# A change to a kernel

A Trainium2 kernel in Tile. Each change is traced through the code before it is run; then its result is given, and at the end why.

## The inputs

From the reference program:

~~~python
D_MODEL = 1024
BATCH = 1
SEQ = 2048
DEPTH = 1
D_SSM = D_MODEL
SSM_HEAD_DIM = 64
SSM_HEADS = D_SSM // SSM_HEAD_DIM
SSM_GROUPS = 2
SSM_STATE = 128
CONV_WIDTH = 5
CHUNK = 128
D_XBC = D_SSM + 2 * SSM_GROUPS * SSM_STATE
ATTN_HEAD_DIM = 64
ATTN_HEADS = D_MODEL // ATTN_HEAD_DIM
ATTN_KV_HEADS = 4
D_ATTN = ATTN_HEADS * ATTN_HEAD_DIM
D_KV = ATTN_KV_HEADS * ATTN_HEAD_DIM
WINDOW = 128
BLOCK = 128
D_MIX = D_SSM + D_ATTN
D_FF = 4 * D_MODEL
EPS = 1e-6
IN_SIZES = (D_SSM, D_XBC, 2 * SSM_HEADS, D_ATTN, D_KV, D_KV)
D_IN = sum(IN_SIZES)
IN_OFFSETS = tuple(int(o) for o in np.cumsum(IN_SIZES)[:-1])
kernel_name = "hybrid_ssd_swa_encoder_layer"
_drawn_inputs = setup_inputs
def setup_inputs(seed: int = 0) -> dict:
    key = jax.random.key(seed)
    ks = jax.random.split(key, 18)
    f32 = jnp.float32
    nrm = lambda k, shape, scale: jax.random.normal(k, shape, f32) * scale
    gain = lambda k, shape: 1.0 + 0.05 * jax.random.normal(k, shape, f32)
    dt0 = jnp.exp(jax.random.uniform(ks[5], (DEPTH, 2, SSM_HEADS), f32,
                                     jnp.log(1e-3), jnp.log(1e-1)))
    dt_bias = dt0 + jnp.log(-jnp.expm1(-dt0))
    a_log = jnp.log(jax.random.uniform(ks[6], (DEPTH, 2, SSM_HEADS), f32, 1.0, 16.0))
    return {
        "x": nrm(ks[0], (BATCH, SEQ, D_MODEL), 1.0),
        "norm_mix_pre": gain(ks[1], (DEPTH, D_MODEL)),
        "w_in": nrm(ks[2], (DEPTH, D_MODEL, D_IN), D_MODEL ** -0.5),
        "conv_w": nrm(ks[3], (DEPTH, CONV_WIDTH, D_XBC), CONV_WIDTH ** -0.5),
        "conv_b": nrm(ks[4], (DEPTH, D_XBC), 0.01),
        "dt_bias": dt_bias,
        "a_log": a_log,
        "d_skip": gain(ks[7], (DEPTH, SSM_HEADS)),
        "ssm_norm": gain(ks[8], (DEPTH, D_SSM)),
        "attn_sink": nrm(ks[9], (DEPTH, ATTN_HEADS), 0.5),
        "w_out": nrm(ks[10], (DEPTH, D_MIX, D_MODEL), D_MIX ** -0.5),
        "norm_mix_post": gain(ks[11], (DEPTH, D_MODEL)),
        "norm_mlp_pre": gain(ks[12], (DEPTH, D_MODEL)),
        "w_up": nrm(ks[13], (DEPTH, D_MODEL, D_FF), D_MODEL ** -0.5),
        "w_down": nrm(ks[14], (DEPTH, D_FF, D_MODEL), D_FF ** -0.5),
        "norm_mlp_post": gain(ks[15], (DEPTH, D_MODEL)),
    }
def setup_inputs(seed=0):
    import zlib
    import numpy as np
    out = dict(_drawn_inputs(seed))
    spreads = {}
    factors = {'conv_b': 4.877, 'd_skip': 3.48, 'attn_sink': 8.0}
    for name, (base, spread) in spreads.items():
        noise = np.random.default_rng([zlib.crc32(name.encode()), seed]).standard_normal(out[name].shape)
        drawn = base * np.exp(spread * noise) if base else spread * noise
        out[name] = __import__('jax').numpy.asarray(drawn.astype(out[name].dtype))
    for name, factor in factors.items():
        out[name] = (out[name] * factor).astype(out[name].dtype)
    return out
~~~

## The kernel

This version passes the check below. Parts that the changes do not touch are left out, as marked.

~~~python
from contextlib import ExitStack
import numpy as np
import concourse.bass as bass
import concourse.tile as tile
from concourse import mybir
F32 = mybir.dt.float32
F32R = mybir.dt.float32r
AF = mybir.ActivationFunctionType
ALU = mybir.AluOpType
PSUM = bass.MemoryType.PSUM
DRAM = bass.MemoryType.DRAM
P = 128
D = 1024
T = 2048
TH = 1024
TB = 512
H = 16
NCH = T // P
EPS = 1e-6
# ... lines 20 to 25 stand in the diff
        self.ctx, self.tc, self.nc, self.a, self.out = ctx, tc, tc.nc, a, out
# ... lines 27 to 35 stand in the diff
        self.d_k = d("dk", [2, 256, T])
        self.d_v = d("dv", [NCH, P, 512])
        self.d_z = d("dz", [8, P, T])
        self.d_xh = d("dxh", [12, P, 130])
        self.d_x = d("dx", [NCH, P, D])
        self.d_bt = d("dbt", [NCH, P, 256])
        self.d_bc = d("dbc", [4, P, T])
        self.d_sm = d("dsm", [NCH, P, 288])
        self.d_pb = d("dpb", [NCH, P, D])
# ... lines 45 to 92 stand in the diff
        self.nc.scalar.copy(hi, src)
        self.nc.vector.tensor_sub(lo, src, hi.bitcast(F32))
    def wchunk(self, src):
        raw = self.wp.tile([P, 4, P], F32, tag="wr", name="wr", bufs=3)
        self.nc.sync.dma_start(raw, src)
        w = self.wp.tile([P, 2, 4, P], F32R, tag="ws", name="ws", bufs=4)
        self.split(w[:, 0], w[:, 1], raw)
        return w
    def gemm(self, srcs, acts, evict):
        nc = self.nc
        ws = [self.wchunk(s) for s in srcs]
        nk = 4 * len(ws)
        for b in range(len(acts[0])):
            ps = self.pg.tile([P, TB], F32, tag="g", name="psg")
            for k in range(nk):
                w, s = ws[k // 4], acts[k][b]
                nc.tensor.matmul(ps, w[:, 0, k % 4], s[:, 0], start=k == 0, stop=False)
# ... lines 110 to 157 stand in the diff
        for kc in range(2):
            raw = pool.tile([P, 4, 288], F32, tag="cv", name="dtvr", bufs=6)
            nc.sync.dma_start(raw, a["w_dtv"][kc])
            hi = pool.tile([P, 4, 288], F32R, tag="cv", name="dtvh", bufs=6)
            lo = pool.tile([P, 4, 288], F32R, tag="cv", name="dtvl", bufs=6)
            self.split(hi, lo, raw)
            whi.append(hi)
            wlo.append(lo)
        sm = lambda n: pool.tile([P, 8, 32], F32, tag=n, name=n, bufs=1)
        raw = sm("dtraw")
# ... lines 168 to 178 left out
            v = pool.tile([P, 4, 2, 64], F32R, tag="st", name="vst")
# ... lines 180 to 202 left out
        for c0 in (0, 4):
# ... lines 204 to 221 left out
    def proj_k(self, pool, hf, h):
        nc, a = self.nc, self.a
        for j in range(2):
            def ev(ps, b):
                t0 = hf * TH + b * TB
                hi = pool.tile([P, TB], F32R, tag="st", name="khi")
                lo = pool.tile([P, TB], F32R, tag="st", name="klo")
                self.split(hi, lo, ps)
                nc.sync.dma_start(self.d_k[0, j * P:(j + 1) * P, t0:t0 + TB], hi.bitcast(F32))
                nc.sync.dma_start(self.d_k[1, j * P:(j + 1) * P, t0:t0 + TB], lo.bitcast(F32))
            self.gemm([a["w_in"][28 + j, kc] for kc in range(2)], h, ev)
            yield
    def proj_q(self, pool, hf, h):
        nc, a = self.nc, self.a
        for j in range(8):
            def ev(ps, b):
                t0 = hf * TH + b * TB
                hi = pool.tile([P, TB], F32R, tag="st", name="qhi")
                lo = pool.tile([P, TB], F32R, tag="st", name="qlo")
                sc = self.qs[:, j:j + 1]
                nc.scalar.activation(hi, ps, AF.Copy, scale=sc)
                nc.vector.scalar_tensor_tensor(lo, ps, sc, hi.bitcast(F32), ALU.mult, ALU.subtract)
                nc.sync.dma_start(self.d_q[0, j * P:(j + 1) * P, t0:t0 + TB], hi.bitcast(F32))
# ... lines 245 to 256 stand in the diff
            yield
    def proj_xbc(self, pool, hf, h):
        nc, a = self.nc, self.a
        for j in range(12):
            raw = pool.tile([P, 1156], F32, tag="cv", name="craw", bufs=6)
            if hf:
                n, s0, c0, nch = 896, 126, 9, 7
                nc.vector.memset(raw[:, 1024:1026], 0.0)
            else:
                n, s0, c0, nch = 1152, 0, 0, 9
# ... lines 267 to 287 left out
                    st = pool.tile([P, TB], F32, tag="st", name="xst")
# ... lines 289 to 294 left out
            yield
    def carry_step(self, carry, ps, g, td, first):
        nc = self.nc
        c = carry[:, g * 512:(g + 1) * 512]
        if first:
            nc.vector.tensor_copy(c, ps)
            return
        cv = c.rearrange("p (h d) -> p h d", d=64)
        nc.gpsimd.tensor_mul(cv, cv, td[:, g * 8:(g + 1) * 8, None].broadcast_to([P, 8, 64]))
# ... lines 304 to 310 stand in the diff
    def ssd_back(self, pool):
        nc = self.nc
        carry = pool.tile([P, D], F32, tag="carry", name="carry_b", bufs=1)
        for c in range(NCH - 1, 0, -1):
            X = pool.tile([P, D], F32, tag="X", name="Xb")
            nc.sync.dma_start(X, self.d_x[c])
            bt = pool.tile([P, 256], F32, tag="bt", name="btb")
            nc.sync.dma_start(bt, self.d_bt[c])
            sm = pool.tile([P, 288], F32, tag="sm", name="smb")
            nc.sync.dma_start(sm, self.d_sm[c])
            for g in range(2):
                xw = self.wx(pool, X, sm[:, 48:64], g)
                ps = self.ps("psb")
                nc.tensor.matmul(ps, bt[:, g * P:(g + 1) * P], xw, start=True, stop=True)
# ... lines 325 to 395 stand in the diff
                nc.gpsimd.tensor_mul(v3(y), v3(X[:, gs]), hb(self.dsk))
                nc.vector.tensor_add(y, y, pdiag)
                for ok, state, o in ((c > 0, carry, 0), (c < NCH - 1, None, 16)):
                    if not ok:
                        continue
                    po = self.ps("pso")
# ... lines 402 to 408 stand in the diff
                    nc.tensor.matmul(ps, bt[:, g * P:(g + 1) * P], xw, start=True, stop=True)
                    self.carry_step(carry, ps, g, sm[:, 64:80], c == 0)
                yield
                sz = pool.tile([P, 4, P], F32, tag="sz", name="sz")
                nc.sync.dma_start(sz, self.d_z[4 * g:4 * g + 4, :, c * P:(c + 1) * P].rearrange("j p t -> p j t"))
                pt = self.ps("pst")
                for i in range(4):
# ... lines 416 to 421 stand in the diff
        for n in blocks:
            kb0, kb1 = max(n - 1, 0), min(n + 1, NCH - 1) + 1
            nk = kb1 - kb0
            W = nk * P
            bias = self.bias[:, (kb0 - n + 1) * P:(kb0 - n + 1) * P + W]
            for g in range(4):
                kt = []
# ... lines 429 to 442 left out
                for r in range(4):
# ... lines 444 to 451 left out
                    p4.append(p)
                hs = slice(g * 4, g * 4 + 4)
                nc.vector.tensor_mul(m[:, 0], m[:, 0], self.hc[:, 0, hs])
                nc.vector.tensor_add(m[:, 1], m[:, 0], self.sink[:, hs])
                nc.scalar.activation(m[:, 1], m[:, 1], AF.Exp)
                for r in range(4):
                    hd = g * 4 + r
                    nc.scalar.activation(p4[r][:, :W], p4[r][:, :W], AF.Exp, bias=m[:, 0, r:r + 1],
                                         scale=float(np.float32(SLOPES[hd])), accum_out=m[:, 2, r:r + 1])
# ... lines 461 to 467 stand in the diff
                    pt = self.ps("pspt")
                    for r in range(4):
                        nc.tensor.transpose(pt[:, r * P:(r + 1) * P], p4[r][:, kb * P:(kb + 1) * P], self.ident)
                    hl = pool.tile([P, 2, TB], F32R, tag="pt", name="pt")
# ... lines 472 to 478 stand in the diff
                for rr in range(2):
                    nc.sync.dma_start(
# ... lines 481 to 546 stand in the diff
                    nc.vector.tensor_sub(s[:, 1], t, s[:, 0].bitcast(F32))
                    sl.append(s)
# ... lines 549 to 628 stand in the diff
    tri = np.stack([s <= l, s >= l, s > l, s < l], 1).astype(f)
    mask = np.stack([np.where(s <= l, 0, NEG), np.where(s >= l, 0, NEG)], 1).astype(f)
    q, k = np.arange(P)[:, None], np.arange(3 * P)[None, :]
    dist = np.abs(k - P - q)
    bias = np.where(dist <= P, -dist, NEG).astype(f)
    p = np.arange(P)
    row = np.zeros((P, 19), f)
    row[:, 0] = np.where(p % 32 >= 16, -1, 0)
    row[:, 1] = (p % 64 < 32)
    row[:, 2] = (p % 64 >= 32)
    row[:, 3:] = (p[:, None] % 16) == np.arange(16)[None, :]
    sl = np.array(SLOPES, f)
    qs = np.zeros((P, 8), f)
    for j in range(8):
# ... lines 643 to 650 stand in the diff
def _arrays(x, norm_mix_pre, w_in, conv_w, conv_b, dt_bias, a_log, d_skip, ssm_norm,
            attn_sink, w_out, norm_mix_post, norm_mlp_pre, w_up, w_down, norm_mlp_post):
# ... lines 653 to 675 stand in the diff
         for n, v in arrays.items()}
    out = nc.dram_tensor("out_dram", (8, P, T), F32, kind="ExternalOutput").ap()
    with tile.TileContext(nc) as tc:
        layer(tc, a, out)
def kernel(**inputs):
    import concourse.bacc as _bacc
    from concourse.bass_utils import run_bass_kernel_spmd as _run
# ... lines 683 to 688 left out
~~~

## The check

Each version is built for the chip and then run in the instruction-level simulator with its race detector on. The run must end, and the outputs must be finite and agree with the reference within bounds. A version can fail by a data race, a semaphore race, a deadlock, NaN or inf, wrong values, a read of memory that it has not written, or a refusal by the build. The simulator fills memory that was never written with NaN and refuses most reads of bytes that still belong to an earlier tile. Tile gives a tile its slot at its first write; tiles of one tag take their slots in the order in which the code first writes them, while other ready work may be reordered; a deadlock over slots is found when the kernel is built.

## Change 1, to the kernel above

~~~diff
--- before.py
+++ after.py
@@ -20,6 +20,9 @@
 NEG = -1e30
 LN_SCALE = 2.0 ** -44
 LN_BIAS = -22.0 * float(np.log(2.0))
+VECS = ("norm_mix_pre", "ssm_norm", "norm_mix_post", "norm_mlp_pre", "norm_mlp_post")
+PACK = (("ident", 128), ("tri", 512), ("bias", 384), ("row", 19), ("qs", 8), ("head", 32), ("conv_w", 60), ("conv_b", 12))
+NPACK = sum(w for _, w in PACK)
 SLOPES = [2.0 ** (-8.0 * (h + 1) / H) for h in range(H)]
 class Layer:
     def __init__(self, ctx, tc, a, out):
@@ -27,9 +30,10 @@
         nc = self.nc
         self.cp = ctx.enter_context(tc.tile_pool(name="const", bufs=1))
         self.wp = ctx.enter_context(tc.tile_pool(name="wts", bufs=1))
-        self.ap_ = ctx.enter_context(tc.tile_pool(name="act", bufs=21))
-        self.pg = ctx.enter_context(tc.tile_pool(name="psg", bufs=3, space=PSUM))
-        self.psd = ctx.enter_context(tc.tile_pool(name="pss", bufs=5, space=PSUM))
+        self.ap_ = ctx.enter_context(tc.tile_pool(name="act", bufs=16))
+        self.tp = ctx.enter_context(tc.tile_pool(name="tmp", bufs=3))
+        self.pg = ctx.enter_context(tc.tile_pool(name="psg", bufs=2, space=PSUM))
+        self.psd = ctx.enter_context(tc.tile_pool(name="pss", bufs=6, space=PSUM))
         dp = ctx.enter_context(tc.tile_pool(name="scr", bufs=1, space=DRAM))
         d = lambda n, s: dp.tile(s, F32, tag=n, name=n)
         self.d_q = d("dq", [2, D, T])
@@ -45,48 +49,58 @@
         self.d_g = d("dg", [8, P, T])
         self.d_y = d("dy", [8, P, T])
         self.d_x2 = d("dx2", [8, P, T])
-        self.consts()
-    def consts(self):
-        nc, a = self.nc, self.a
-        def c(name, shape, src=None):
-            t = self.cp.tile(shape, F32, tag=name, name=name)
-            nc.sync.dma_start(t, a[name] if src is None else src)
-            return t
-        def r(name, src):
-            t = self.cp.tile(list(src.shape), F32R, tag=name, name=name)
-            nc.vector.tensor_copy(t, src)
-            return t
-        self.vec = {n: c(n, [P, 8]) for n in
-                    ("norm_mix_pre", "ssm_norm", "norm_mix_post", "norm_mlp_pre", "norm_mlp_post")}
+        self.d_h = d("dh", [8, P, 2, 2, TB])
+        self.d_mix = d("dmix", [8, P, T])
+        self.d_rr = d("drr", [P, T])
+        self.d_xs = d("dxs", [P, T])
+        self.d_gs = d("dgs", [P, T])
+    def consts_first(self):
+        nc, a = self.nc, self.a
+        v = self.cp.tile([P, 5, 8], F32, tag="vec", name="vec")
+        nc.sync.dma_start(v, a["c_vec"])
+        self.vec = {n: v[:, i] for i, n in enumerate(VECS)}
         self.eps = self.cp.tile([P, 2], F32, tag="eps", name="eps")
         nc.vector.memset(self.eps[:, 0:1], EPS * LN_SCALE)
         nc.vector.memset(self.eps[:, 1:2], LN_BIAS)
         self.ones = self.cp.tile([P, P], F32, tag="ones", name="ones")
         nc.vector.memset(self.ones, 1.0)
-        self.ident = c("c_ident", [P, P])
-        tri = c("c_tri", [P, 4, P])
+    def consts(self):
+        nc, a = self.nc, self.a
+        pk = self.cp.tile([P, NPACK], F32, tag="pack", name="pack")
+        nc.sync.dma_start(pk, a["c_pack"])
+        o = 0
+        v = {}
+        for n, w in PACK:
+            v[n] = pk[:, o:o + w]
+            o += w
+        self.ident = v["ident"]
+        tri = v["tri"].rearrange("p (a l) -> p a l", a=4)
         self.LE, self.GE, self.GT, self.LT = (tri[:, i] for i in range(4))
+        self.bias, self.rowc, self.qs = v["bias"], v["row"], v["qs"]
+        self.hc = v["head"].rearrange("p (a h) -> p a h", a=2)
+        self.cw = v["conv_w"].rearrange("p (j k) -> p j k", k=5)
+        self.cb = v["conv_b"]
         msk = self.wp.tile([P, 4, P], F32, tag="wr", name="msk", bufs=3)[:, :2]
         nc.sync.dma_start(msk, a["c_mask"])
-        self.identr = r("identr", self.ident)
-        self.maskr = r("maskr", msk)
-        self.bias = c("c_bias", [P, 384])
-        self.rowc = c("c_row", [P, 19])
-        self.qs = c("c_qs", [P, 8])
-        self.hc = c("c_head", [P, 2, H])
-        self.cw = c("conv_w", [P, 12, 5])
-        self.cb = c("conv_b", [P, 12])
-        bc = lambda n, w: c(n, [P, w], a[n].broadcast_to([P, w]))
-        self.dtb = bc("dt_bias", 32)
-        self.A = bc("a_log", 32)
-        self.dsk = bc("d_skip", H)
-        self.sink = bc("attn_sink", H)
+        self.identr = self.cp.tile([P, P], F32R, tag="identr", name="identr")
+        nc.vector.tensor_copy(self.identr, self.ident)
+        self.maskr = self.cp.tile([P, 2, P], F32R, tag="maskr", name="maskr")
+        nc.vector.tensor_copy(self.maskr, msk)
+        hp = self.cp.tile([P, 96], F32, tag="hp", name="hp")
+        nc.sync.dma_start(hp, a["c_hp"].broadcast_to([P, 96]))
+        self.dtb, self.A, self.dsk, self.sink = hp[:, 0:32], hp[:, 32:64], hp[:, 64:80], hp[:, 80:96]
         nc.scalar.activation(self.A, self.A, AF.Exp)
         nc.vector.tensor_scalar(self.A, self.A, -1.0, None, ALU.mult)
         self.sinks = self.cp.tile([P, H], F32, tag="sinks", name="sinks")
         nc.vector.tensor_mul(self.sinks, self.sink, self.hc[:, 1])
     def ps(self, name="pss"):
         return self.psd.tile([P, TB], F32, tag="s", name=name)
+    def ld(self, name):
+        return self.tp.tile([P, TB], F32, tag="ld", name=name)
+    def gld(self, src):
+        t = self.tp.tile([P, TB], F32, tag="gl", name="gld")
+        self.nc.sync.dma_start(t, src)
+        return t
     def slot(self, name="slot"):
         return self.ap_.tile([P, 2, TB], F32R, tag="a", name=name)
     def split(self, hi, lo, src):
@@ -110,48 +124,66 @@
                 nc.tensor.matmul(ps, w[:, 0, k % 4], s[:, 1], start=False, stop=False)
                 nc.tensor.matmul(ps, w[:, 1, k % 4], s[:, 0], start=False, stop=k == nk - 1)
             evict(ps, b)
-    def sumsq(self, pool, srcs):
+    def sqacc(self, srcs):
         nc = self.nc
         acc = None
         for s in srcs:
-            t = pool.tile([P, TB], F32, tag="nt", name="sq")
+            t = self.tp.tile([P, TB], F32, tag="nt", bufs=4, name="sq")
             nc.scalar.activation(t, s, AF.Square)
             if acc is None:
                 acc = t
             else:
                 nc.vector.tensor_add(acc, acc, t)
+        return acc
+    def sumsq(self, srcs):
+        return self.bsum(self.sqacc(srcs))
+    def bsum(self, acc):
         ps = self.ps("ssq")
-        nc.tensor.matmul(ps, self.ones, acc, start=True, stop=True)
+        self.nc.tensor.matmul(ps, self.ones, acc, start=True, stop=True)
         return ps
-    def rsqrt(self, pool, v):
-        nc = self.nc
-        y = pool.tile([P, TB], F32, tag="nt", name="rs_y")
+    def rsqrt(self, v):
+        nc = self.nc
+        y = self.tp.tile([P, TB], F32, tag="nt", bufs=4, name="rs_y")
         nc.scalar.activation(y, v, AF.Ln, scale=LN_SCALE)
         nc.scalar.activation(y, y, AF.Exp, bias=self.eps[:, 1:2], scale=-0.5)
-        t = pool.tile([P, TB], F32, tag="nt", name="rs_t")
+        t = self.tp.tile([P, TB], F32, tag="nt", bufs=4, name="rs_t")
         nc.vector.scalar_tensor_tensor(t, v, -0.5, y, ALU.mult, ALU.mult)
         nc.vector.tensor_mul(t, t, y)
         nc.vector.scalar_tensor_tensor(y, t, 1.5, y, ALU.add, ALU.mult)
         return y
-    def rnorm(self, pool, srcs):
-        v = pool.tile([P, TB], F32, tag="nt", name="rn_v")
-        self.nc.vector.tensor_scalar(v, self.sumsq(pool, srcs), 1.0 / D, EPS, ALU.mult, ALU.add)
-        return self.rsqrt(pool, v)
-    def load_h(self, pool, hf, h):
+    def rnorm(self, srcs):
+        return self.rnorm_ps(self.sumsq(srcs))
+    def rnorm_of(self, acc):
+        return self.rnorm_ps(self.bsum(acc))
+    def rnorm_ps(self, ps):
+        v = self.tp.tile([P, TB], F32, tag="nt", bufs=4, name="rn_v")
+        self.nc.vector.tensor_scalar(v, ps, 1.0 / D, EPS, ALU.mult, ALU.add)
+        return self.rsqrt(v)
+    def load_h(self, pool, hf, h, first=False):
         nc, a = self.nc, self.a
         for b in range(2):
             t0 = hf * TH + b * TB
-            def load(kt):
-                x = pool.tile([P, TB], F32, tag="xin", name="xin", bufs=4)
+            xs = []
+            for kt in range(8):
+                x = pool.tile([P, TB], F32, tag="xin", name="xin", bufs=8)
                 nc.sync.dma_start(x, a["xT"][kt, :, t0:t0 + TB])
-                return x
-            r = self.rnorm(pool, map(load, range(8)))
+                xs.append(x)
+            if first and b == 0:
+                self.consts_first()
+            r = self.rnorm(xs)
             for kt in range(8):
-                x = load(kt)
+                x = xs[kt]
                 nc.vector.scalar_tensor_tensor(x, x, self.vec["norm_mix_pre"][:, kt:kt + 1], r, ALU.mult, ALU.mult)
                 s = self.slot("h")
                 self.split(s[:, 0], s[:, 1], x)
                 h[kt][b] = s
+                if hf:
+                    nc.sync.dma_start(self.d_h[kt, :, b], s.bitcast(F32))
+    def reload_h(self, h):
+        for b in range(2):
+            for kt in range(8):
+                h[kt][b] = s = self.slot("hr")
+                self.nc.sync.dma_start(s.bitcast(F32), self.d_h[kt, :, b])
     def dtv(self, pool, hf, h):
         nc, a = self.nc, self.a
         whi, wlo = [], []
@@ -245,12 +277,12 @@
                 nc.sync.dma_start(self.d_q[1, j * P:(j + 1) * P, t0:t0 + TB], lo.bitcast(F32))
             self.gemm([a["w_in"][20 + j, kc] for kc in range(2)], h, ev)
             yield
-    def proj_z(self, pool, hf, h):
+    def proj_z(self, hf, h):
         nc, a = self.nc, self.a
         for j in range(8):
             def ev(ps, b):
                 t0 = hf * TH + b * TB
-                z = pool.tile([P, TB], F32, tag="st", name="z")
+                z = self.ld("z")
                 nc.scalar.activation(z, ps, AF.Silu)
                 nc.sync.dma_start(self.d_z[j, :, t0:t0 + TB], z)
             self.gemm([a["w_in"][j, kc] for kc in range(2)], h, ev)
@@ -304,7 +336,7 @@
         nc.vector.tensor_add(c, c, ps)
     def wx(self, pool, X, ws, g):
         nc = self.nc
-        xw = pool.tile([P, 8, 64], F32, tag="xw", name="xw", bufs=2)
+        xw = pool.tile([P, 8, 64], F32, tag="xw", name="xw", bufs=1)
         nc.gpsimd.tensor_mul(xw, X[:, g * 512:(g + 1) * 512].rearrange("p (h d) -> p h d", d=64),
                              ws[:, g * 8:(g + 1) * 8, None].broadcast_to([P, 8, 64]))
         return xw.rearrange("p h d -> p (h d)")
@@ -325,71 +357,78 @@
                 self.carry_step(carry, ps, g, sm[:, 80:96], c == NCH - 1)
             nc.sync.dma_start(self.d_pb[c - 1], carry)
             yield
-    def ssd_fwd(self, pool, c0, c1, st):
-        nc = self.nc
-        if c0 == 0:
-            st["carry"] = pool.tile([P, D], F32, tag="carry", name="carry_f", bufs=1)
-        carry = st["carry"]
+    def ssd_prep(self, pool, c):
+        nc = self.nc
         rc = self.rowc
         delta = rc[:, 3:19]
-        for c in range(c0, c1):
-            X = pool.tile([P, D], F32, tag="X", name="X")
-            nc.sync.dma_start(X, self.d_x[c])
-            bt = pool.tile([P, 256], F32, tag="bt", name="bt")
-            nc.sync.dma_start(bt, self.d_bt[c])
-            sm = pool.tile([P, 288], F32, tag="sm", name="sm")
-            nc.sync.dma_start(sm, self.d_sm[c])
-            bc = pool.tile([P, 4, P], F32, tag="bc", name="bc")
-            nc.sync.dma_start(bc, self.d_bc[:, :, c * P:(c + 1) * P].rearrange("j p t -> p j t"))
+        X = pool.tile([P, D], F32, tag="X", name="X")
+        nc.sync.dma_start(X, self.d_x[c])
+        sm = pool.tile([P, 288], F32, tag="sm", name="sm")
+        nc.sync.dma_start(sm, self.d_sm[c])
+        bc = pool.tile([P, 4, P], F32, tag="bc", name="bc")
+        nc.sync.dma_start(bc, self.d_bc[:, :, c * P:(c + 1) * P].rearrange("j p t -> p j t"))
+        bt = pool.tile([P, 256], F32, tag="bt", name="bt")
+        nc.sync.dma_start(bt, self.d_bt[c])
+        pr = self.ps("psr")[:, :P]
+        for o, tri in ((0, self.LE), (64, self.GE)):
+            nc.tensor.matmul(pr[o:o + 32], sm[:, 96 + o:128 + o], tri, start=True, stop=False)
+            nc.tensor.matmul(pr[o:o + 32], sm[:, 224 + o // 2:256 + o // 2], self.ident, start=False, stop=True)
+            nc.tensor.matmul(pr[o + 32:o + 64], sm[:, 128 + o:160 + o], tri, start=True, stop=True)
+        hi = pool.tile([P, P], F32R, tag="r1", name="rhi", bufs=1)
+        nc.scalar.copy(hi, pr)
+        sp = pool.tile([P, P], F32R, tag="r2", name="rsp", bufs=1)
+        nc.vector.scalar_tensor_tensor(sp, hi.bitcast(F32), rc[:, 0:1], pr, ALU.mult, ALU.add)
+        spf = sp.bitcast(F32)
+        lhs = pool.tile([P, P], F32R, tag="r3", name="rlhs", bufs=2)
+        nc.vector.tensor_scalar(lhs, spf, rc[:, 1:2], rc[:, 2:3], ALU.mult, ALU.add)
+        tr = pool.tile([P, P], F32, tag="r4", name="rtr", bufs=1)
+        nc.vector.tensor_scalar(tr, spf, rc[:, 2:3], rc[:, 1:2], ALU.mult, ALU.add)
+        rhs = []
+        for g in range(2):
+            t = pool.tile([P, 8, P], F32R, tag="rhs", name="rrhs", bufs=3)
+            nc.gpsimd.tensor_mul(t, tr[:, None, :].broadcast_to([P, 8, P]),
+                                 delta[:, 8 * g:8 * g + 8, None].broadcast_to([P, 8, P]))
+            rhs.append(t.rearrange("p h l -> p (h l)"))
+        pc = self.ps("pscb")
+        for g in range(2):
+            nc.tensor.matmul(pc[:, g * P:(g + 1) * P], bc[:, g], bc[:, 2 + g], start=True, stop=True)
+        cb = pool.tile([P, 2, P], F32, tag="cb", name="cb", bufs=2)
+        nc.scalar.copy(cb, pc[:, :256].rearrange("p (g l) -> p g l", g=2))
+        return X, sm, bc, bt, lhs, rhs, cb
+    def ssd_fwd(self, pool):
+        nc = self.nc
+        carry = pool.tile([P, D], F32, tag="carry", name="carry_f", bufs=1)
+        nxt = self.ssd_prep(pool, 0)
+        for c in range(NCH):
+            X, sm, bc, bt, lhs, rhs, cb = nxt
             if c < NCH - 1:
                 pb = pool.tile([P, D], F32, tag="pb", name="pb", bufs=1)
                 nc.sync.dma_start(pb, self.d_pb[c])
-            pr = self.ps("psr")[:, :P]
-            for o, tri in ((0, self.LE), (64, self.GE)):
-                nc.tensor.matmul(pr[o:o + 32], sm[:, 96 + o:128 + o], tri, start=True, stop=False)
-                nc.tensor.matmul(pr[o:o + 32], sm[:, 224 + o // 2:256 + o // 2], self.ident, start=False, stop=True)
-                nc.tensor.matmul(pr[o + 32:o + 64], sm[:, 128 + o:160 + o], tri, start=True, stop=True)
-            hi = pool.tile([P, P], F32R, tag="r1", name="rhi", bufs=1)
-            nc.scalar.copy(hi, pr)
-            sp = pool.tile([P, P], F32R, tag="r2", name="rsp", bufs=1)
-            nc.vector.scalar_tensor_tensor(sp, hi.bitcast(F32), rc[:, 0:1], pr, ALU.mult, ALU.add)
-            spf = sp.bitcast(F32)
-            lhs = pool.tile([P, P], F32R, tag="r3", name="rlhs", bufs=1)
-            nc.vector.tensor_scalar(lhs, spf, rc[:, 1:2], rc[:, 2:3], ALU.mult, ALU.add)
-            tr = pool.tile([P, P], F32, tag="r4", name="rtr", bufs=1)
-            nc.vector.tensor_scalar(tr, spf, rc[:, 2:3], rc[:, 1:2], ALU.mult, ALU.add)
-            rhs = pool.tile([P, H, P], F32R, tag="rhs", name="rrhs", bufs=1)
-            nc.gpsimd.tensor_mul(rhs, tr[:, None, :].broadcast_to([P, H, P]),
-                                 delta[:, :, None].broadcast_to([P, H, P]))
-            rhs = rhs.rearrange("p h l -> p (h l)")
-            pc = self.ps("pscb")
-            for g in range(2):
-                nc.tensor.matmul(pc[:, g * P:(g + 1) * P], bc[:, g], bc[:, 2 + g], start=True, stop=True)
-            cb = pool.tile([P, 2, P], F32, tag="cb", name="cb", bufs=1)
-            nc.scalar.copy(cb, pc[:, :256].rearrange("p (g l) -> p g l", g=2))
-            yield
+            gsum = None
             for g in range(2):
                 gs = slice(g * 512, (g + 1) * 512)
                 pdiag = self.ps("psy")
-                for q in (2 * g, 2 * g + 1):
+                for q in range(2):
                     E = []
                     for d in range(2):
                         pu = self.ps("psu")
-                        nc.tensor.matmul(pu, lhs[64 * d:64 * d + 64], rhs[64 * d:64 * d + 64, q * TB:(q + 1) * TB],
+                        nc.tensor.matmul(pu, lhs[64 * d:64 * d + 64], rhs[g][64 * d:64 * d + 64, q * TB:(q + 1) * TB],
                                          start=True, stop=False)
                         nc.tensor.matmul(pu, self.identr, self.maskr[:, d:d + 1].broadcast_to([P, 4, P]),
                                          start=False, stop=True)
-                        e = pool.tile([P, TB], F32, tag="E", name="E", bufs=4)
+                        e = pool.tile([P, TB], F32, tag="E", name="E", bufs=3)
                         nc.scalar.activation(e, pu, AF.Exp)
                         E.append(e)
-                    nc.gpsimd.tensor_add(E[0], E[0], E[1])
+                    nc.vector.tensor_add(E[0], E[0], E[1])
                     Ev = E[0].rearrange("p (h l) -> p h l", l=P)
                     nc.vector.tensor_mul(Ev, Ev, cb[:, g:g + 1].broadcast_to([P, 4, P]))
                     for i in range(4):
-                        h = q * 4 + i
+                        h = g * 8 + q * 4 + i
                         nc.tensor.matmul(pdiag[:, (h % 8) * 64:(h % 8 + 1) * 64], E[0][:, i * P:(i + 1) * P],
                                          X[:, h * 64:(h + 1) * 64], start=True, stop=True)
                     yield
+                if g == 0 and c < NCH - 1:
+                    nxt = self.ssd_prep(pool, c + 1)
                 hb = lambda x: x[:, g * 8:(g + 1) * 8, None].broadcast_to([P, 8, 64])
                 v3 = lambda x: x.rearrange("p (h d) -> p h d", d=64)
                 y = pool.tile([P, 512], F32, tag="y", name="y")
@@ -402,7 +441,7 @@
                     nc.tensor.matmul(po, bc[:, 2 + g], (carry if o == 0 else pb)[:, gs], start=True, stop=True)
                     t = pool.tile([P, 512], F32, tag="yt", name="yt")
                     nc.vector.tensor_mul(v3(t), v3(po), hb(sm[:, o:o + 16]))
-                    nc.gpsimd.tensor_add(y, y, t)
+                    nc.vector.tensor_add(y, y, t)
                 if c < NCH - 1:
                     xw = self.wx(pool, X, sm[:, 32:48], g)
                     ps = self.ps("psf")
@@ -416,6 +455,14 @@
                     nc.tensor.transpose(pt[:, i * P:(i + 1) * P], y[:, i * P:(i + 1) * P], self.ident)
                 nc.vector.tensor_mul(sz, sz, pt.rearrange("p (j t) -> p j t", j=4))
                 nc.sync.dma_start(self.d_g[4 * g:4 * g + 4, :, c * P:(c + 1) * P].rearrange("j p t -> p j t"), sz)
+                sq = pool.tile([P, 4, P], F32, tag="yt", name="gsq")
+                nc.scalar.activation(sq, sz, AF.Square)
+                s = pool.tile([P, P], F32, tag="gsum", name="gsum")
+                nc.vector.reduce_sum(s, sq.rearrange("p j t -> p t j"), axis=mybir.AxisListType.X)
+                if g:
+                    nc.vector.tensor_add(s, s, gsum)
+                    nc.sync.dma_start(self.d_gs[:, c * P:(c + 1) * P], s)
+                gsum = s
                 yield
     def attention(self, pool, blocks):
         nc = self.nc
@@ -461,7 +508,7 @@
                 nc.vector.tensor_add(m[:, 3], m[:, 1], m[:, 2])
                 nc.vector.reciprocal(m[:, 3], m[:, 3])
                 for r in range(4):
-                    nc.gpsimd.tensor_scalar(p4[r][:, :W], p4[r][:, :W], m[:, 3, r:r + 1], 1.0, ALU.mult, ALU.mult)
+                    nc.vector.tensor_scalar(p4[r][:, :W], p4[r][:, :W], m[:, 3, r:r + 1], None, ALU.mult)
                 yield
                 po = self.ps("psav")
                 for kb in range(nk):
@@ -472,7 +519,7 @@
                     self.split(hl[:, 0], hl[:, 1], pt)
                     for s in range(2):
                         nc.tensor.matmul(po, v[:, kb], hl[:, s], start=kb == 0 and s == 0, stop=kb == nk - 1 and s == 1)
-                o = pool.tile([64, 4, P], F32, tag="o", name="o")
+                o = pool.tile([64, 4, P], F32, tag="o", name="o", bufs=1)
                 of = o.rearrange("p r t -> p (r t)")
                 nc.scalar.copy(of, po[64:128])
                 nc.vector.tensor_add(of, of, po[0:64])
@@ -481,66 +528,80 @@
                         self.d_y[2 * g + rr, :, n * P:(n + 1) * P].rearrange("(r d) t -> d r t", d=64),
                         o[:, 2 * rr:2 * rr + 2])
                 yield
-    def tail(self, pool, hf):
-        nc, a = self.nc, self.a
-        t0 = hf * TH
-        tok = lambda b: slice(t0 + b * TB, t0 + (b + 1) * TB)
-        fa = lambda n: [pool.tile([P, 2, TB], F32, tag="f", name=n, bufs=8) for _ in range(8)]
-        act = [[None, None] for _ in range(8)]
+    def load(self, src, name):
+        t = self.ld(name)
+        self.nc.sync.dma_start(t, src)
+        return t
+    def wo_attn_prep(self, b):
+        nc = self.nc
+        act = []
         for kt in range(8):
-            for b in range(2):
-                y = pool.tile([P, TB], F32, tag="ld", name="yld", bufs=3)
-                nc.sync.dma_start(y, self.d_y[kt, :, tok(b)])
-                act[kt][b] = s = self.slot("ya")
-                self.split(s[:, 0], s[:, 1], y)
-        mix = fa("mix")
+            y = self.gld(self.d_y[kt, :, b * TB:(b + 1) * TB])
+            s = self.slot("ya")
+            self.split(s[:, 0], s[:, 1], y)
+            act.append([s])
+        return act
+    def wo_attn(self, b, act):
+        nc, a = self.nc, self.a
         for j in range(8):
-            self.gemm([a["w_out"][j, 2 + kc] for kc in range(2)], act,
-                      lambda ps, b: nc.scalar.copy(mix[j][:, b], ps))
+            def ev(ps, _):
+                t = self.ld("mev")
+                nc.scalar.copy(t, ps)
+                nc.scalar.dma_start(self.d_mix[j, :, b * TB:(b + 1) * TB], t)
+            self.gemm([a["w_out"][j, 2 + kc] for kc in range(2)], act, ev)
             yield
-        act = [[None, None] for _ in range(8)]
+    def wo_ssm_prep(self, b):
+        nc = self.nc
+        tok = slice(b * TB, (b + 1) * TB)
+        r = self.rnorm_ps(self.bsum(self.gld(self.d_gs[:, tok])))
+        act = []
+        for kt in range(8):
+            g = self.gld(self.d_g[kt, :, tok])
+            nc.vector.scalar_tensor_tensor(g, g, self.vec["ssm_norm"][:, kt:kt + 1], r, ALU.mult, ALU.mult)
+            s = self.slot("ga")
+            self.split(s[:, 0], s[:, 1], g)
+            act.append([s])
+        return act
+    def wo_ssm(self, b, act, pool, mix):
+        nc, a = self.nc, self.a
+        for j in range(8):
+            def ev(ps, _):
+                t = pool.tile([P, TB], F32, tag="mix", name="mix")
+                nc.sync.dma_start(t, self.d_mix[j, :, b * TB:(b + 1) * TB])
+                nc.vector.tensor_add(t, t, ps)
+                mix.append(t)
+            self.gemm([a["w_out"][j, kc] for kc in range(2)], act, ev)
+            yield
+    def post(self, b, mix):
+        nc = self.nc
+        tok = slice(b * TB, (b + 1) * TB)
+        r = self.rnorm(mix)
+        for j in range(8):
+            x = self.load(self.a["xT"][j, :, tok], "xld")
+            m = mix[j]
+            nc.vector.scalar_tensor_tensor(m, m, self.vec["norm_mix_post"][:, j:j + 1], r, ALU.mult, ALU.mult)
+            nc.vector.tensor_add(m, m, x)
+            nc.sync.dma_start(self.d_x2[j, :, tok], m)
+        nc.sync.dma_start(self.d_xs[:, tok], self.sqacc(mix))
+    def tok(self, hf, b):
+        return slice(hf * TH + b * TB, hf * TH + (b + 1) * TB)
+    def mlp(self, pool, hf, facc):
+        nc, a = self.nc, self.a
+        h2 = [[None, None] for _ in range(8)]
         for b in range(2):
-            def load(kt):
-                g = pool.tile([P, TB], F32, tag="ld", name="gld", bufs=3)
-                nc.sync.dma_start(g, self.d_g[kt, :, tok(b)])
-                return g
-            r = self.rnorm(pool, map(load, range(8)))
-            for kt in range(8):
-                g = load(kt)
-                nc.vector.scalar_tensor_tensor(g, g, self.vec["ssm_norm"][:, kt:kt + 1], r, ALU.mult, ALU.mult)
-                act[kt][b] = s = self.slot("ga")
-                self.split(s[:, 0], s[:, 1], g)
-        for j in range(8):
-            self.gemm([a["w_out"][j, kc] for kc in range(2)], act,
-                      lambda ps, b: nc.vector.tensor_add(mix[j][:, b], mix[j][:, b], ps))
-            yield
-        h2 = [[None, None] for _ in range(8)]
-        r2 = []
-        for b in range(2):
-            r = self.rnorm(pool, [mix[j][:, b] for j in range(8)])
             for j in range(8):
-                x = pool.tile([P, TB], F32, tag="ld", name="xld", bufs=3)
-                nc.sync.dma_start(x, a["xT"][j, :, tok(b)])
-                m = mix[j][:, b]
-                nc.vector.scalar_tensor_tensor(m, m, self.vec["norm_mix_post"][:, j:j + 1], r, ALU.mult, ALU.mult)
-                nc.vector.tensor_add(m, m, x)
-                nc.sync.dma_start(self.d_x2[j, :, tok(b)], m)
+                m = self.gld(self.d_x2[j, :, self.tok(hf, b)])
                 h2[j][b] = s = self.slot("h2")
                 w = self.vec["norm_mlp_pre"][:, j:j + 1]
                 nc.scalar.activation(s[:, 0], m, AF.Copy, scale=w)
                 nc.vector.scalar_tensor_tensor(s[:, 1], m, w, s[:, 0].bitcast(F32), ALU.mult, ALU.subtract)
-            rr = pool.tile([P, TB], F32, tag="r2", name="r2", bufs=2)
-            y = self.rnorm(pool, [mix[j][:, b] for j in range(8)])
-            nc.vector.tensor_mul(rr, y, y)
-            r2.append(rr)
-        facc = fa("facc")
         for qt in range(4):
             ff = []
             for i in range(8):
                 sl = []
                 def up(ps, b):
-                    s = self.slot("ff") if 2 * i + b < 5 else pool.tile([P, 2, TB], F32R, tag="ff", name="ff", bufs=11)
-                    t = pool.tile([P, TB], F32, tag="ld", name="relu", bufs=3)
+                    s = pool.tile([P, 2, TB], F32R, tag="ff", name="ff", bufs=15)
+                    t = self.ld("relu")
                     nc.scalar.activation(t, ps, AF.Relu)
                     nc.scalar.activation(s[:, 0], t, AF.Square)
                     nc.vector.tensor_mul(t, t, t)
@@ -549,80 +610,127 @@
                 self.gemm([a["w_up"][qt * 8 + i, kc] for kc in range(2)], h2, up)
                 ff.append(sl)
                 yield
-            for j in range(8):
-                def down(ps, b):
-                    f = facc[j][:, b]
-                    if qt == 0:
-                        nc.scalar.copy(f, ps)
-                    else:
-                        nc.vector.tensor_add(f, f, ps)
-                self.gemm([a["w_down"][j, 2 * qt + kc] for kc in range(2)], ff, down)
-                yield
-        for b in range(2):
-            ps = self.sumsq(pool, [facc[j][:, b] for j in range(8)])
-            v = pool.tile([P, TB], F32, tag="nt", name="fv")
-            nc.vector.tensor_mul(v, r2[b], r2[b])
-            nc.vector.tensor_mul(v, v, ps)
-            nc.vector.tensor_scalar(v, v, 1.0 / D, EPS, ALU.mult, ALU.add)
-            r = self.rsqrt(pool, v)
-            nc.vector.tensor_mul(r, r, r2[b])
-            for j in range(8):
-                x = pool.tile([P, TB], F32, tag="ld", name="x2ld", bufs=3)
-                nc.sync.dma_start(x, self.d_x2[j, :, tok(b)])
-                f = facc[j][:, b]
-                nc.vector.scalar_tensor_tensor(f, f, self.vec["norm_mlp_post"][:, j:j + 1], r, ALU.mult, ALU.mult)
-                nc.vector.tensor_add(f, f, x)
-                nc.sync.dma_start(self.out[j, :, tok(b)], f)
-        yield
-def weave(main, sides, ratio=1):
-    import itertools
-    side = itertools.chain(*sides)
-    acc = 0.0
-    for _ in main:
-        acc += ratio
-        while acc >= 1:
-            acc -= 1
-            next(side, None)
-    return side
+            for bs in (((0,), (1,)) if hf and qt == 3 else ((0, 1),)):
+                for j in range(8):
+                    def down(ps, i):
+                        f = facc[j][:, bs[i]]
+                        if qt == 0:
+                            nc.scalar.copy(f, ps)
+                        else:
+                            nc.vector.tensor_add(f, f, ps)
+                    self.gemm([a["w_down"][j, 2 * qt + kc] for kc in range(2)], [[f[b] for b in bs] for f in ff], down)
+                    yield
+                if qt == 1:
+                    for b in range(2):
+                        y = self.rnorm_ps(self.bsum(self.load(self.d_xs[:, self.tok(hf, b)], "xsld")))
+                        nc.vector.tensor_mul(y, y, y)
+                        nc.sync.dma_start(self.d_rr[:, self.tok(hf, b)], y)
+                if qt == 3:
+                    for b in bs:
+                        self.final(hf, b, facc)
+    def final(self, hf, b, facc):
+        nc = self.nc
+        tok = self.tok(hf, b)
+        ps = self.sumsq([facc[j][:, b] for j in range(8)])
+        rr = self.load(self.d_rr[:, tok], "rr")
+        v = self.tp.tile([P, TB], F32, tag="nt", name="fv", bufs=4)
+        nc.vector.tensor_mul(v, rr, rr)
+        nc.vector.tensor_mul(v, v, ps)
+        nc.vector.tensor_scalar(v, v, 1.0 / D, EPS, ALU.mult, ALU.add)
+        r = self.rsqrt(v)
+        nc.vector.tensor_mul(r, r, rr)
+        for j in range(8):
+            x = self.load(self.d_x2[j, :, tok], "x2ld")
+            f = facc[j][:, b]
+            nc.vector.scalar_tensor_tensor(f, f, self.vec["norm_mlp_post"][:, j:j + 1], r, ALU.mult, ALU.mult)
+            nc.vector.tensor_add(f, f, x)
+            nc.sync.dma_start(self.out[j, :, tok], f)
+def take(it, n):
+    for _ in range(n):
+        if next(it, it) is it:
+            return
 def run_all(it):
     for _ in it:
         pass
+def weave(tc, main, side, n_main, n_side, boost):
+    done = 0
+    for i, _ in enumerate(main):
+        want = n_side * (i + 1) // n_main
+        with tc.high_priority(offset=boost):
+            take(side, want - done)
+        done = want
+    with tc.high_priority(offset=boost):
+        take(side, n_side - done)
 def chain(*gs):
     for g in gs:
         yield from g
-def layer(tc, a, out):
+def both(a, na, b, nb):
+    i = j = 0
+    while i < na or j < nb:
+        if i * nb <= j * na and i < na:
+            next(a, None)
+            i += 1
+        else:
+            next(b, None)
+            j += 1
+        yield
+def layer(tc, a, out, boost=2000):
     with ExitStack() as ctx:
         L = Layer(ctx, tc, a, out)
-        att_ctx = ExitStack()
-        ph = lambda: [[None, None] for _ in range(8)]
-        pool = lambda st, n, side, bufs=2: st.enter_context(tc.tile_pool(name=n, bufs=bufs, side=side, reuse_waits="tile"))
-        patt = pool(att_ctx, "att", "right")
-        p1 = ExitStack()
-        pp = pool(p1, "p1", "left", 4)
-        att = None
-        for hf in (1, 0):
-            h = ph()
-            L.load_h(pp, hf, h)
-            main = chain(L.dtv(pp, hf, h), L.proj_k(pp, hf, h), L.proj_xbc(pp, hf, h), L.proj_q(pp, hf, h), L.proj_z(pp, hf, h))
-            if hf == 1:
-                run_all(main)
+        nc = tc.nc
+        nc.scalar.preload_act_table_set("natural_log_exp_and_others")
+        def pool(n, side, bufs=2):
+            st = ExitStack()
+            return st.enter_context(tc.tile_pool(name=n, bufs=bufs, side=side, reuse_waits="tile")), st
+        slots = lambda: [[None, None] for _ in range(8)]
+        pa, sa = pool("att", "right")
+        pp, s1 = pool("p1", "left", 4)
+        h = slots()
+        L.load_h(pp, 1, h, True)
+        L.consts()
+        att = L.attention(pa, range(NCH - 1, -1, -1))
+        run_all(chain(L.dtv(pp, 1, h), L.proj_k(pp, 1, h), L.proj_xbc(pp, 1, h), L.proj_q(pp, 1, h)))
+        h = slots()
+        L.load_h(pp, 0, h)
+        weave(tc, chain(L.dtv(pp, 0, h), L.proj_xbc(pp, 0, h), L.proj_k(pp, 0, h), L.proj_q(pp, 0, h)),
+              att, 27, 56, boost)
+        s1.close()
+        sp, s2 = pool("ssd", "left")
+        back, fwd = L.ssd_back(sp), L.ssd_fwd(sp)
+        weave(tc, L.proj_z(0, h), both(back, 15, att, 24), 8, 39, boost)
+        h = slots()
+        L.reload_h(h)
+        weave(tc, L.proj_z(1, h), both(fwd, 32, att, 24), 8, 56, boost)
+        w3, w2 = L.wo_attn_prep(3), L.wo_attn_prep(2)
+        weave(tc, chain(L.wo_attn(3, w3), L.wo_attn(2, w2)), both(fwd, 32, att, 24), 16, 56, boost)
+        run_all(att)
+        sa.close()
+        pm, s3 = pool("mix", "right", 12)
+        w0, w1 = L.wo_attn_prep(0), L.wo_attn_prep(1)
+        weave(tc, chain(L.wo_attn(0, w0), L.wo_attn(1, w1)), fwd, 16, 32, boost)
+        act = L.wo_ssm_prep(0)
+        for b in range(4):
+            mix = []
+            m = L.wo_ssm(b, act, pm, mix)
+            if b < 2:
+                weave(tc, m, fwd, 8, 16, boost)
             else:
-                att = L.attention(patt, range(15, -1, -1))
-                import itertools
-                weave(main, [itertools.islice(att, 56)], 56 / 36)
-        p1.close()
-        s_ctx = ExitStack()
-        sp = pool(s_ctx, "ssd", "left")
-        st = {}
-        weave(chain(L.ssd_back(sp), L.ssd_fwd(sp, 0, 16, st)), [att], 72 / (15 + 16 * 9))
-        run_all(att)
-        s_ctx.close()
-        att_ctx.close()
-        t_ctx = ExitStack()
-        tp = pool(t_ctx, "tail", "left", 4)
+                run_all(m)
+            if b == 1:
+                run_all(fwd)
+                s2.close()
+                nc.scalar.preload_act_table_set("natural_log_exp_and_others")
+            if b < 3:
+                act = L.wo_ssm_prep(b + 1)
+            L.post(b, mix)
+        s3.close()
+        pt, s5 = pool("mlp", "left")
+        pf, s4 = pool("f", "left", 8)
+        fa = lambda n: [pf.tile([P, 2, TB], F32, tag="f", name=n) for _ in range(8)]
         for hf in (0, 1):
-            run_all(L.tail(tp, hf))
-        t_ctx.close()
+            run_all(L.mlp(pt, hf, fa("facc")))
+        s4.close()
+        s5.close()
 def _consts():
     f = np.float32
     s, l = np.arange(P)[:, None], np.arange(P)[None, :]
@@ -643,8 +751,8 @@
         qs[:64, j] = f(0.125) / sl[2 * j]
         qs[64:, j] = f(0.125) / sl[2 * j + 1]
     head = np.broadcast_to(np.stack([-sl, f(1) / sl])[None], (P, 2, H))
-    return {"c_ident": np.eye(P, dtype=f), "c_tri": tri, "c_mask": mask, "c_bias": bias,
-            "c_row": row, "c_qs": qs, "c_head": head}
+    return {"ident": np.eye(P, dtype=f), "tri": tri, "mask": mask, "bias": bias,
+            "row": row, "qs": qs, "head": head}
 def _tiles(w):
     K, N = w.shape
     return w.reshape(K // 512, 4, P, N // P, P).transpose(3, 0, 2, 1, 4)
@@ -653,23 +761,22 @@
     vec = lambda v: np.asarray(v)[0].reshape(8, P).T
     w = np.asarray(w_in)[0]
     z, xbc, dt, q, k, v = np.split(w, [1024, 2560, 2592, 3616, 3872], axis=1)
+    c = _consts()
+    c["conv_w"] = np.asarray(conv_w)[0].reshape(5, 12, P).transpose(2, 1, 0)
+    c["conv_b"] = np.asarray(conv_b)[0].reshape(12, P).T
+    one = lambda v: np.asarray(v)[0].reshape(1, -1)
     d = {
         "xT": np.asarray(x)[0].T.reshape(8, P, T),
         "w_in": _tiles(np.concatenate([z, xbc, q, k], 1)),
         "w_dtv": np.concatenate([v, dt], 1).reshape(2, 4, P, 288).transpose(0, 2, 1, 3),
-        "conv_w": np.asarray(conv_w)[0].reshape(5, 12, P).transpose(2, 1, 0),
-        "conv_b": np.asarray(conv_b)[0].reshape(12, P).T,
-        "dt_bias": np.asarray(dt_bias)[0].reshape(1, 32),
-        "a_log": np.asarray(a_log)[0].reshape(1, 32),
-        "d_skip": np.asarray(d_skip)[0].reshape(1, H),
-        "attn_sink": np.asarray(attn_sink)[0].reshape(1, H),
         "w_out": _tiles(np.asarray(w_out)[0]),
         "w_up": _tiles(np.asarray(w_up)[0]),
         "w_down": _tiles(np.asarray(w_down)[0]),
-        "norm_mix_pre": vec(norm_mix_pre), "ssm_norm": vec(ssm_norm), "norm_mix_post": vec(norm_mix_post),
-        "norm_mlp_pre": vec(norm_mlp_pre), "norm_mlp_post": vec(norm_mlp_post),
+        "c_vec": np.stack([vec(v) for v in (norm_mix_pre, ssm_norm, norm_mix_post, norm_mlp_pre, norm_mlp_post)], 1),
+        "c_pack": np.concatenate([c[n].reshape(P, w) for n, w in PACK], 1),
+        "c_mask": c["mask"],
+        "c_hp": np.concatenate([one(dt_bias), one(a_log), one(d_skip), one(attn_sink)], 1),
     }
-    d.update(_consts())
     return {n: np.ascontiguousarray(v) for n, v in d.items()}
 def build(nc, arrays):
     a = {n: nc.dram_tensor(n + "_dram", v.shape, mybir.dt.from_np(v.dtype), kind="ExternalInput").ap()
~~~

### Trace

1. Hunks, in the diff's order.
- `VECS`, `PACK` and `NPACK` name packed constants. `act` drops from 21 to 16 slots, a `tmp` pool appears, and PSUM becomes 2 (`g`) + 6 (`s`).
- Scratch `d_h, d_mix, d_rr, d_xs, d_gs` is added. Constants are split into `consts_first` and `consts`.
- `ld`, `gld` and the `nt` helpers move into `tmp`. `load_h` keeps eight `xin` tiles and saves `d_h`; `reload_h` is new.
- `proj_z` stages through `ld`. `xw` goes to one buffer.
- `ssd_prep` is split out and pipelined one chunk ahead. `rhs` has 3 buffers, `r3` 2, `cb` 2, `E` 3. `gsum` goes to `d_gs`.
- Some gpsimd operations move to vector, and the attention `o` gets one buffer.
- `tail` becomes `wo_attn`, `wo_ssm`, `post`, `mlp` and `final`, with `ff` at 15 buffers and `facc` in its own pool.
- `weave`, `both` and `layer` are rewritten with boosted priority. The host arrays are packed.

2. Constants. The widths 128+512+384+19+8+32+60+12 give `NPACK` = 1155. The host concatenates `c[n].reshape(P, w)` in the same order. `head` is (128,2,16) = 32, and `conv_w` is (128,12,5) = 60, viewed with `k=5`. `c_hp` is 32+32+16+16 = 96 and matches the slices. `c_vec` is (128,5,8). Are `ones` and `eps` written before the first `rnorm`? `if first and b == 0: self.consts_first()` stands before it, so yes.

3. PSUM: 2 + 6 one-bank tiles is 8 banks, exactly the number the Trainium skill gives. `fwd` holds `pdiag` across yields. `attention` takes `psav` after its mid-group yield and drains it before the next. Six slots cover that.

4. Generator counts. The old ratios give attention 56+72 = 128 yields, 8 per block. Planned side takes are 56, 24, 24, 24, again 128. The first 56 cover blocks 15 to 9, and block 9 needs keys 8 to 10, all in the half done first. If `main` has more than 27 yields, `want` exceeds 56, but by then `proj_k` of half 0 has been traced (it precedes `proj_q`), and block 8 finds key block 7. `take(side, negative)` does nothing.

5. `ssd_fwd`: two yields from `q`, one after the carry, one at the end, so 4 per group and 8 per chunk, 128 in all. Takes are 32+32+32+16+16 = 128. `back` has 15 yields, writing `d_pb[14]` down to `d_pb[0]` before `fwd` starts. Chunks 0 to 3 read `d_z` columns 0 to 511, written by `proj_z(0, h)`.

6. `rhs` with three buffers: chunk c holds two. `ssd_prep(c + 1)` follows the g=0 `q` loop, so its first tile takes the third slot and its second takes that of `rhs[0]`, whose readers are all traced. `lhs`, `X`, `sm`, `bc`, `bt` and `cb` need two each and have two. `carry` has one slot; `carry_b` has ended.

7. Gate norm. `gsum` adds four j per group, and g=1 adds the g=0 sum and stores it. `bsum` sums over partitions, so 1024 channels are covered. `wo_ssm_prep(0)` needs chunks 0 to 3; 96 yields have finished 12 chunks. Preps 2 and 3 follow `run_all(fwd)`.

8. `wo_attn_prep(3)` and `(2)` read blocks 8 to 15; at least 104 attention yields have finished blocks 15 to 3. Preps 0 and 1 follow `run_all(att)`. Each pair takes 16 slots of 16. `mix` has 12 buffers: eight for b, then four, and the fifth of b+1 waits on `post(b)`, traced earlier. That wait can be met.

9. `post` writes `d_xs` from updated `mix`. `mlp` reads it at `qt == 1`, squares the rsqrt and stores `d_rr`. `final` reads `d_rr` after `qt == 3` and uses rr·rr·ps/D + EPS, the old formula.

10. `mlp` slots. `h2` takes all 16 `a` slots. Each `up` call runs `s = pool.tile([P, 2, TB], F32R, tag="ff", name="ff", bufs=15)`. For i = 0, `gemm` runs `for b in range(len(acts[0]))` with two entries, giving tiles (0,0) and (0,1). Trip i = 3 gives the 7th and 8th. Trip i = 7 gives (7,0) as the 15th and (7,1) as the 16th. The old code had 5 from `slot("ff")` plus 11, which is 16. Question: can the 16th be written with 15 slots?

11. Its slot must come from an earlier `ff` tile of the same `qt`. Tile (0,0) is read by the down gemm for every j, the last at j = 7, since `acts` is `[[f[b] for b in bs] for f in ff]` with `bs = (0, 1)`. Every other `ff` tile also has readers up to j = 7. So the write of (7,1) waits for some tile's last reader in the j = 7 gemm.

12. Could reordering free it? The b = 0 down gemms need only (0..7,0), all within the first 15. The `g` tag has two slots, taken in code order: j0b0, j0b1, j1b0, j1b1, j2b0. j0b0 finishes. j0b1 can accumulate k = 0 to 6 but then needs (7,1), so it keeps its bank. j1b0 passes through the other bank. j1b1 takes that bank and stalls at k = 7 likewise. j2b0 finds no slot, so j = 7 is never reached and (0,0) is never released. The cycle closes on every order: (7,1) waits on (0,0), (0,0) waits on j7b0, j7b0 waits on a `g` bank, and the bank waits on (7,1).

13. Does a space refusal come earlier? In the last phase, per partition: `act` 65536, `wts` 6144+16384, `tmp` 20480, `ff` 61440, `f` 32768, constants 160+8+512+4620+512+1024+384+64 = 7284. The sum is 210036 bytes, against about 208 KiB = 212992 usable in the Trainium skill. It fits, apart from padding. The earlier phases in which `att` is open have hidden tiles, so no total can be formed for them.

14. Remaining places. `preload_act_table_set` and `high_priority` are builder calls whose bodies are not printed; the Trainium skill does not say. The gpsimd-to-vector moves have SBUF operands. `nt` at four holds r, acc and one square, with one spare.

15. Weighing. Data flow through the new DRAM scratch holds, and the bank and `fwd` yield counts agree. The `ff` count does not: 16 live tiles meet 15 slots on the first `qt` of the first half, with no schedule that escapes. Slots are decided at build, so a deadlock found there is expected first. A refusal over an unseen builder rule is the lesser alternative.

Verdict before the run: it deadlocks (chance of passing: 4 in 100).

### Result

The version deadlocked.

~~~text
DeadlockException: Deadlock detected!
Tile h2_21551 (needed by I-21552, InstActivation from kernel.py::596) is waiting for a slot of tag 'a' of pool 'act' (bufs=16); all of that tag's slots are held by h2_16987, h2_16992, h2_16997, h2_17002, h2_17007, h2_17012, h2_17017, h2_17022, h2_17027, h2_17032, h2_17037, h2_17042, h2_17047, h2_17052, h2_17057, h2_17062.
Tile gld_21564 (needed by I-21565, InstDMACopy from kernel.py::102) is waiting for a slot of tag 'gl' of pool 'tmp' (bufs=3); all of that tag's slots are held by gld_21549, gld_21554, gld_21559.
Tile ff_17635 (needed by I-17638, InstActivation from kernel.py::606) is waiting for a slot of tag 'ff' (without tag= or offset=, a tile's tag is its name) of pool 'mlp' (bufs=15); all of that tag's slots are held by ff_17100, ff_17131, ff_17172, ff_17203, ff_17244, ff_17275, ff_17316, ff_17347, ff_17388, ff_17419, ff_17460, ff_17491, ff_17532, ff_17563, ff_17604.
Tile ws_17829 (needed by I-17830, InstTensorCopy from kernel.py::107) is waiting for a slot of tag 'ws' (without tag= or offset=, a tile's tag is its name) of pool 'wts' (bufs=4); all of that tag's slots are held by ws_17648, ws_17710, ws_17767, ws_17772.
Tile psg_17775 (needed by I-17776, InstMatmult from kernel.py::123) is waiting for a slot of tag 'g' of pool 'psg' (bufs=2); all of that tag's slots are held by psg_17677, psg_17739.
Tile wr_17894 (needed by I-17895, InstDMACopy from kernel.py::111) is waiting for a slot of tag 'wr' (without tag= or offset=, a tile's tag is its name) of pool 'wts' (bufs=3); all of that tag's slots are held by wr_17827, wr_17832, wr_17889.
If the tiles on a line above must be live at the same time, raise bufs= for their tag or give some of them another tag.
  line 792, in kernel: build(nc, arrays)
  line 785, in build: with tile.TileContext(nc) as tc:
~~~

## Trying a fix

Steps 10 to 12 found it: `ff_17635` is tile (7,1), and the 15 listed holders are its elders; `psg_17677` and `psg_17739` are the stalled banks. The repair supplies a 16th `ff` slot and pays its 4096 bytes partly from `gl`, whose tiles are used singly.

~~~diff
--- before.py
+++ after.py
@@ -99,5 +99,5 @@
         return self.tp.tile([P, TB], F32, tag="ld", name=name)
     def gld(self, src):
-        t = self.tp.tile([P, TB], F32, tag="gl", name="gld")
+        t = self.tp.tile([P, TB], F32, tag="gl", name="gld", bufs=2)
         self.nc.sync.dma_start(t, src)
         return t
@@ -601,5 +601,5 @@
                 sl = []
                 def up(ps, b):
-                    s = pool.tile([P, 2, TB], F32R, tag="ff", name="ff", bufs=15)
+                    s = pool.tile([P, 2, TB], F32R, tag="ff", name="ff", bufs=16)
                     t = self.ld("relu")
                     nc.scalar.activation(t, ps, AF.Relu)
~~~

All 16 `ff` tiles of a `qt` can now be written before its down gemms, so both banks drain. Step 13's 210036 bytes become 210036 + 4096 - 2048 = 212084, within about 208 KiB; padding leaves little margin. Each `gld` tile is consumed before the next is needed, so two slots suffice. The remaining risk is a race or wrong value that the deadlock hid, since the simulator has not yet run this version. Chance of passing: 77 in 100.

The patched version passed the check.

The pass confirms that the deadlock is gone, that no second fault showed, and that the space fits. The patch cures the fault; it was not run on a chip. It gives up one `gl` buffer, so fewer `gld` loads can be in flight ahead of their readers. The two hunks were run together, so the run does not prove that the `gl` cut was needed. By step 13's count, 16 `ff` slots without that cut would need 214132 bytes, above about 208 KiB.

## Why change 1 failed

The rule that decides is that a tile keeps its slot until its last reader. It fits the message; the stated slot rule gives only when a slot is taken. What protected the lines before was the old split: 5 tiles from `slot("ff")` and 11 from the pool, 16 in all.

With two `g` banks taken in code order, the down gemms cannot reach j = 7, where the first `ff` tile is released, before the 16th is written, so 15 slots are one too few.

On a chip. The build stops while the instructions are being ordered, so no program exists and nothing reaches a chip.

The trace in hindsight. The verdict before the run was right. Steps 10 to 12 decided it and hold. Recounted: 1155 packed columns, 128 attention and 128 `fwd` yields, 210036 bytes. The result settles the doubt of step 13, that a space refusal might come first; the build reached slot ordering, and the patched version, 212084 bytes before padding, fits. Step 4 rested on the left-out `dtv`, on whose yields the count 27 depends; step 14 left `preload_act_table_set` and `high_priority` unseen, and the patched version uses both and passes. The trace named no second fault, and none showed.

To carry over. When a change moves tiles to another tag or pool, or lowers `bufs`, count how many must be live together before the first release, here the 8 × 2 of one `qt` with readers up to j = 7 of the down gemms, and compare that with the new `bufs`.
